# A change to a kernel

A Trainium2 kernel in Tile for eight cores. Each change is traced through the code before it is run; then its result is given, and at the end why.

## The inputs

From the reference program:

~~~python
D_MODEL = 1024
BATCH = 1
SEQ = 512
DEPTH = 1
MIX_WIDTH = 256
CONV_K = 3
GMLP_GROUPS = 4
GMLP_CHUNK = 128
HEAD_DIM = 64
SB_HEADS = MIX_WIDTH // HEAD_DIM
FOX_HEADS = MIX_WIDTH // HEAD_DIM
Q_BLOCK = 128
N_BRANCH = 4
FFN_HIDDEN = -(-8 * D_MODEL // (3 * 256)) * 256
EPS = 1e-6
IN_SPLIT_SIZES = (MIX_WIDTH, MIX_WIDTH, MIX_WIDTH, 2 * MIX_WIDTH, MIX_WIDTH, MIX_WIDTH, MIX_WIDTH,
                  MIX_WIDTH, MIX_WIDTH, MIX_WIDTH, FOX_HEADS, N_BRANCH * D_MODEL)
N_IN = sum(IN_SPLIT_SIZES)
kernel_name = 'hybrid_gated_conv_gmlp_stickbreak_fox'
_drawn_inputs = setup_float32
def setup_float32(seed: int = 0) -> dict:
    key = jax.random.key(0)
    ks = jax.random.split(key, 16)
    f32 = jnp.float32
    nrm = lambda k, shape: jax.random.normal(k, shape, f32)
    return {
        'x': nrm(ks[0], (BATCH, SEQ, D_MODEL)),
        'norm_mix_g': 1.0 + 0.05 * nrm(ks[1], (DEPTH, D_MODEL)),
        'w_in': nrm(ks[2], (DEPTH, D_MODEL, N_IN)) * D_MODEL ** -0.5,
        'w_conv': nrm(ks[3], (DEPTH, CONV_K, MIX_WIDTH)) * CONV_K ** -0.5,
        'w_spatial': nrm(ks[4], (DEPTH, GMLP_GROUPS, GMLP_CHUNK, GMLP_CHUNK)) * GMLP_CHUNK ** -0.5,
        'b_spatial': 1.0 + 0.1 * nrm(ks[5], (DEPTH, GMLP_GROUPS, GMLP_CHUNK)),
        'gmlp_ln_g': 1.0 + 0.05 * nrm(ks[6], (DEPTH, MIX_WIDTH)),
        'gmlp_ln_b': 0.02 * nrm(ks[7], (DEPTH, MIX_WIDTH)),
        'fox_q_norm_g': 1.0 + 0.05 * nrm(ks[8], (DEPTH, HEAD_DIM)),
        'fox_k_norm_g': 1.0 + 0.05 * nrm(ks[9], (DEPTH, HEAD_DIM)),
        'fox_forget_b': 2.0 + 0.5 * nrm(ks[10], (DEPTH, FOX_HEADS)),
        'w_branch': nrm(ks[11], (DEPTH, N_BRANCH, MIX_WIDTH, D_MODEL)) * MIX_WIDTH ** -0.5,
        'w_out': nrm(ks[12], (DEPTH, D_MODEL, D_MODEL)) * D_MODEL ** -0.5,
        'norm_ffn_g': 1.0 + 0.05 * nrm(ks[13], (DEPTH, D_MODEL)),
        'w_ffn_in': nrm(ks[14], (DEPTH, D_MODEL, 2 * FFN_HIDDEN)) * D_MODEL ** -0.5,
        'w_ffn_out': nrm(ks[15], (DEPTH, FFN_HIDDEN, D_MODEL)) * FFN_HIDDEN ** -0.5,
    }
def setup_float32(seed=0):
    import zlib
    import numpy as np
    out = dict(_drawn_inputs(seed))
    spreads = {}
    factors = {'gmlp_ln_g': 5.007,
     'gmlp_ln_b': 8.0,
     'fox_q_norm_g': 8.0,
     'fox_k_norm_g': 7.116,
     'b_spatial': 2.746,
     'norm_ffn_g': 2.722}
    for name, (base, spread) in spreads.items():
        noise = np.random.default_rng([zlib.crc32(name.encode()), seed]).standard_normal(out[name].shape)
        drawn = base * np.exp(spread * noise) if base else spread * noise
        out[name] = __import__('jax').numpy.asarray(drawn.astype(out[name].dtype))
    for name, factor in factors.items():
        out[name] = (out[name] * factor).astype(out[name].dtype)
    return out
def setup_inputs():
    return {k: jnp.asarray(v).astype(jnp.bfloat16) for k, v in setup_float32(0).items()}
~~~

## The kernel

This version passes the check below.

~~~python
import ml_dtypes
import numpy as np
import concourse.bass as bass
from concourse import mybir
from concourse.libnrt import PhysicalAddress
from concourse.replica_groups import get_dma_mask_from_physical, logical_to_physical_core_id
ALL = ("core_a", "core_b", "hbm")
PAIR = ("core_a", "core_b")
BF = mybir.dt.bfloat16
F32 = mybir.dt.float32
SL = BF
ACT = mybir.ActivationFunctionType
OP = mybir.AluOpType
AX = mybir.AxisListType
ET = mybir.EngineType
P = 128
NIN = 6916
HID = 2816
EPS = 1e-6
NEG = -1e30
def input_shard_spec():
    return {
        "w_conv": (None, None, ALL),
        "w_spatial": (None, PAIR, None, None),
        "b_spatial": (None, PAIR, None),
        "gmlp_ln_g": (None, ALL),
        "gmlp_ln_b": (None, ALL),
        "fox_forget_b": (None, PAIR),
        "w_branch": (None, None, None, ALL),
        "w_out": (None, None, ALL),
        "norm_ffn_g": (None, ALL),
        "w_ffn_out": (None, None, ALL),
    }
def _masks():
    p = np.arange(P)[:, None]
    j = np.arange(P)[None, :]
    masks = np.zeros((2, P, 1536), np.float32)
    for s in range(2):
        slot = (s, 3 - s)
        col = 0
        for kb in range(4):
            for a in range(2):
                if kb >= 2 and a == 0:
                    continue
                masks[s, :, col:col + P] = np.where(kb * P + p < slot[a] * P + j, 0.0, NEG)
                col += P
        for a, n in ((0, 2), (1, 4)):
            for kb in range(n):
                masks[s, :, col:col + P] = np.where(kb * P + j <= slot[a] * P + p, 0.0, NEG)
                col += P
    return masks.astype(ml_dtypes.bfloat16)
def kernel(tc, ins, outs):
    nc = tc.nc
    out = outs[0]
    mask_d = nc.inline_tensor(_masks(), name="mask_tab")
    pid_s = nc.sync.partition_id()
    pid_a = nc.scalar.partition_id()
    pid_v = nc.vector.partition_id()
    V_, S_, G_, T_ = nc.vector, nc.scalar, nc.gpsimd, nc.tensor
    with (
        tc.sbuf_pool(name="sb", bufs=1) as sb,
        tc.psum_pool(name="ps", bufs=1) as ps,
    ):
        def st(shape, dt, name):
            return sb.tile(shape, dt, name=name)
        def pt(shape, dt, name, bank):
            return ps.tile(shape, dt, name=name, tag=f"bank{bank}", bufs=1)
        def mm(o, l, r, start=False, stop=False):
            T_.matmul(out=o, lhsT=l, rhs=r, start=start, stop=stop, skip_group_check=True)
        r_st = st([P, 8, 8], F32, "r_st")
        r_cv = st([P, 8, P], BF, "r_cv")
        r_gm = st([P, 8, P], BF, "r_gm")
        V2 = st([P, 4, P], BF, "V2")
        r_y = st([P, 8, 256], BF, "r_y")
        r_mg = [st([P, 8, P], BF, "r_mga"), st([P, 8, P], BF, "r_mgb"), st([P, 8, 256], BF, "r_mg1")]
        r_h = [st([P, 8, 256], BF, f"r_h{i}") for i in range(2)]
        r_ss = [st([P, 8, 2], F32, f"r_ss{i}") for i in range(2)]
        r_hid = [[st([P, 8, 256], BF, f"r_hid{i}_0"), st([P, 8, 256], BF, f"r_hid{i}_1"), st([P, 4, 384], BF, f"r_hid{i}_2")] for i in range(2)]
        r_o = [st([P, 8, P], BF, f"r_o{i}") for i in range(4)]
        shared = [r_st, V2, r_cv, r_gm, r_y, *r_mg, *r_h, *r_ss, *r_hid[0], *r_hid[1], *r_o]
        with (
            tc.collective(replica_groups=[list(range(8))], shared_outs=[t[:] for t in shared], sems=len(shared) + 2) as cc,
            tc.manual_schedule(engines={ET.PE, ET.Activation, ET.DVE, ET.Pool, ET.SP}),
        ):
            sems = {id(t): s for t, s in zip(shared, cc.sems)}
            sem_hb, sem_own = cc.sems[len(shared):]
            def send(dst, src, pattern="R p f -> S p R f", sem=None, **kw):
                sem = sem or sems[id(dst)]
                inc = cc.remote_dma_broadcast_einops(dst[:], src, remote_sem=sem, repeat=pattern, **kw)
                cc.wait_inc(sem, inc, acquire=[dst[:]])
            def first_engines(mask, n):
                bits = [1 << b for b in range(mask.bit_length()) if mask >> b & 1]
                assert len(bits) >= n
                return sum(bits[:n])
            def route(arm, to):
                phys = [logical_to_physical_core_id(arm.logical - arm.logical % 8 + q) for q in (arm.logical % 8, to)]
                pa = PhysicalAddress.from_phys(phys[1])
                return {"pid": pa.pnc, "routing_id": pa.rid, "dma_engine_mask": first_engines(get_dma_mask_from_physical(*phys), 8), "local_sem": sem_own}
            def gather0(dst, src):
                sem = sems[id(dst)]
                S_.copy(out=dst[:, 0, :], in_=src)
                for arm in tc.SwitchCoreId([ET.Pool], n=128):
                    r = arm.logical % 8
                    if r == 0:
                        cc.wait_inc(sem, 7 * 8, acquire=[dst[:]])
                    else:
                        cc.remote_dma(dst[:, r, :], src, remote_sem=sem, **route(arm, 0))
                        cc.wait_inc(sem_own, 8, acquire_for_writing=[src])
            vq = st([P, 2, P], BF, "vq")
            def place_v():
                V2f = V2[:].rearrange("p c d -> p (c d)")
                S_.copy(out=V2f[:, bass.ds(s_a, P)], in_=vq[:, 0, :])
                S_.copy(out=V2f[:, bass.ds(384 - s_a, P)], in_=vq[:, 1, :])
            def swap_v():
                S_.copy(out=vq[:], in_=tk1[0][:])
                for arm in tc.SwitchCoreId([ET.Pool], n=128):
                    r = arm.logical % 8
                    for a in range(2):
                        c = r % 2 if a == 0 else 3 - r % 2
                        cc.remote_dma(V2[:, c, :], vq[:, a, :], remote_sem=sems[id(V2)], **route(arm, r ^ 1))
                cc.wait_inc(sem_own, 16, acquire_for_writing=[vq[:]])
                cc.wait_inc(sems[id(V2)], 16, acquire=[V2[:]])
            ROWS = {"pattern": "R (i a) f -> S (R i) a f", "sizes": {"a": 8}}
            dma = nc.sync.dma_start
            x = ins["x"][0]
            w_in = ins["w_in"][0].rearrange("(k p) n -> p k n", p=P)
            xt = [st([P, 1024], BF, f"x{c}") for c in range(4)]
            Wqk = st([P, 8, 128], BF, "Wqk")
            Wt = st([P, 8, 256], BF, "Wt")
            Wu = st([P, 8, 66], BF, "Wu")
            Wc = st([P, 8, 96], BF, "Wc")
            Wg = st([P, 8, 4, P], BF, "Wg")
            h64 = (pid_s // 2) * 64
            r32 = pid_s * 32
            def ldx(c):
                dma(out=xt[c][:], in_=x[c * P:(c + 1) * P, :])
            def ldw(t, c0, off, n):
                dma(out=t[:, :, c0:c0 + n], in_=w_in[:, :, bass.ds(off, n)])
            def ldg(n):
                dma(out=Wg[:, :, n, :], in_=w_in[:, :, bass.ds(pid_s * P + (2820 + 1024 * n), P)])
            def ld(shape, name, src):
                t = st(shape, BF, name)
                dma(out=t[:], in_=src)
                return t
            nmg = st([8, P], BF, "nmg")
            hold = {BF: st([1, 2], BF, "holdb"), F32: st([1, 2], F32, "holdf")}
            def after(t):
                dma(out=hold[t.dtype][:], in_=t[0:1, 0:2])
            for i in range(2):
                dma(out=xt[0][:, 512 * i:512 * i + 512], in_=x[0:P, 512 * i:512 * i + 512])
            ldx(1)
            dma(out=nmg[:], in_=ins["norm_mix_g"][0].rearrange("(k p) -> k p", p=P))
            ldx(2)
            ldx(3)
            ldw(Wqk, 64, h64 + 1536, 64)
            ldw(Wt, 64, h64 + 2304, 64)
            ldw(Wu, 64, pid_s // 2 + 2816, 1)
            ldw(Wu, 32, r32 + 1024, 32)
            ldw(Wu, 0, r32 + 768, 32)
            ldw(Wqk, 0, h64 + 1280, 64)
            ldw(Wt, 0, h64 + 2048, 64)
            mask = st([P, 1536], BF, "mask")
            mrow = mask_d[bass.ds(pid_s % 2, 1), :, :].rearrange("o p f -> p (o f)")
            dma(out=mask[:, 0:768], in_=mrow[:, 0:768])
            bfg = ld([P, 1], "bfg", ins["fox_forget_b"][:, :].partition_broadcast(P))
            qg = ld([64, 1], "qg", ins["fox_q_norm_g"][:, :].rearrange("o t -> t o"))
            wconv = ld([32, 3], "wconv", ins["w_conv"][0].rearrange("k c -> c k"))
            kg = ld([64, 1], "kg", ins["fox_k_norm_g"][:, :].rearrange("o t -> t o"))
            for i, j in ((2, 0), (3, 3)):
                ldw(Wt, 64 * i, h64 + (1792 + 256 * j), 64)
            dma(out=mask[:, 768:1536], in_=mrow[:, 768:1536])
            for i in range(3):
                ldw(Wc, 32 * i, r32 + 256 * i, 32)
            ldg(0)
            wsp = ld([P, P], "wsp", ins["w_spatial"][0, 0])
            lng = ld([P, 32], "lng", ins["gmlp_ln_g"][:, :].partition_broadcast(P))
            lnb = ld([P, 32], "lnb", ins["gmlp_ln_b"][:, :].partition_broadcast(P))
            ldg(1)
            bsp = ld([P, P], "bsp", ins["b_spatial"][0].partition_broadcast(P))
            gff = ld([P, 1], "gff", ins["norm_ffn_g"][:, :].rearrange("o t -> t o"))
            ident = st([P, P], BF, "ident")
            ones = st([P, P], BF, "ones")
            nones = st([P, P], BF, "nones")
            negtri = st([P, P], BF, "negtri")
            tri = st([P, P], BF, "tri")
            ident2 = st([P, P], BF, "ident2")
            nhalf = st([P, 8], F32, "nhalf")
            wrm = st([P, 512], BF, "wrm")
            def sel(o, i, op, base, cm, step):
                G_.affine_select(out=o, in_=i, compare_op=op, fill=0.0, base=base, pattern=[[step, P]], channel_multiplier=cm)
            G_.memset(ones[:], 1.0)
            V_.memset(wrm[:], 0.0)
            sel(ident[:], ones[:], OP.is_equal, 0, 1, -1)
            G_.memset(nhalf[:], -0.5)
            G_.memset(nones[:], -1.0)
            sel(negtri[:], nones[:], OP.is_ge, 0, 1, -1)
            sel(tri[:], ones[:], OP.is_ge, 0, -1, 1)
            qfT = st([66, 256], BF, "qfT")
            qgf = st([66, 1], F32, "qgf")
            G_.memset(qgf[64:66, :], 1.0)
            xh = [st([P, 8, 258], BF, f"xh{i}") for i in range(2)]
            xq = st([P, 8, 256], BF, "xq")
            G_.memset(xh[0][:, :, 0:2], 0.0)
            def xn(c, n=P):
                return xh[c // 2][:, :, 2 + c % 2 * P + P - n:2 + c % 2 * P + P]
            xc = st([P, 130], F32, "xc")
            kgf = st([66, 1], F32, "kgf")
            G_.memset(kgf[64:66, :], 1.0)
            def warm(n):
                wps = pt([P, 512], F32, "wps", 0)
                for _ in range(n):
                    mm(wps[:], wrm[:, 0:P], wrm[:], True, True)
            warm(8)
            kT = st([66, 512], BF, "kT")
            qT = st([66, 256], BF, "qT")
            V_.memset(kT[64:66, :], 0.0)
            V_.memset(qT[64:66, :], 0.0)
            junk = st([1, 4], F32, "junk")
            s_a = (pid_a % 2) * P
            s_v = (pid_v % 2) * P
            V_.tensor_copy(out=junk[:, 2:3], in_=wrm[0:1, bass.ds(s_v, 1)])
            S_.activation(out=junk[:, 1:2], in_=wrm[0:1, 0:1], func=ACT.Softplus)
            S_.copy(out=junk[:, 0:1], in_=wrm[0:1, bass.ds(s_a, 1)])
            ssx = st([P, 4], F32, "ssx")
            msx = st([P, 5], F32, "msx")
            rsx = st([P, 4], F32, "rsx")
            xs = [st([P, 1024], BF, f"xs{c}") for c in range(4)]
            ssy = st([P, 2], F32, "ssy")
            for c in range(4):
                sq = sb.tile([P, 1024], BF, name="sqx", bufs=2)
                w = 512 if c < 2 else 1024
                S_.activation(out=sq[:, 0:w], in_=xt[c][:, 0:w], func=ACT.Square, accum_out=ssx[:, c:c + 1])
                if c < 2:
                    sqy = sb.tile([P, 512], BF, name="sqy", bufs=2)
                    V_.scalar_tensor_tensor(out=sqy[:], in0=xt[c][:, 512:1024], scalar=1.0, in1=xt[c][:, 512:1024], op0=OP.mult, op1=OP.mult, accum_out=ssy[:, c:c + 1])
                if c == 0:
                    G_.tensor_scalar(out=msx[:, 4:5], in0=ssx[:, 0:1], scalar1=1024 * EPS, scalar2=None, op0=OP.add)
                    V_.tensor_tensor(out=msx[:, 0:1], in0=msx[:, 4:5], in1=ssy[:, 0:1], op=OP.add)
                elif c == 1:
                    G_.tensor_scalar(out=msx[:, c:c + 1], in0=ssx[:, c:c + 1], scalar1=ssy[:, c:c + 1], scalar2=1024 * EPS, op0=OP.add, op1=OP.add)
                else:
                    G_.tensor_scalar(out=msx[:, c:c + 1], in0=ssx[:, c:c + 1], scalar1=1024 * EPS, scalar2=None, op0=OP.add)
                G_.tensor_tensor(out=rsx[:, c:c + 1], in0=msx[:, c:c + 1], in1=nhalf[:, 0:1], op=OP.pow)
            Wup = st([P, 8, 2, 16], BF, "Wup")
            Wcp = st([P, 3, 8, 2, 16], BF, "Wcp")
            idp = st([32, 2, 16], BF, "idp")
            def perm(o, i):
                G_.tensor_copy(out=o, in_=i)
            tps = [None] * 4
            ND = 6
            def xscale(c):
                (G_ if c == 3 else V_).tensor_scalar(out=xs[c][:], in0=xt[c][:], scalar1=rsx[:, c:c + 1], scalar2=32.0, op0=OP.mult, op1=OP.mult)
            def tp(c):
                tps[c] = (pt([P, ND, P], BF, f"tpd{c}", 1 + c % 2), pt([P, 8 - ND, P], BF, f"tpa{c}", 5 + 2 * (c % 2)))
                for k in range(8):
                    o = tps[c][0][:, k, :] if k < ND else tps[c][1][:, k - ND, :]
                    T_.transpose(out=o, in_=xs[c][:, k * P:(k + 1) * P], identity=ident[:])
            def evac(c):
                V_.tensor_tensor(out=xn(c)[:, 0:ND, :], in0=tps[c][0][:], in1=gmx[:, 0:ND].unsqueeze(2).to_broadcast([P, ND, P]), op=OP.mult)
                for k in range(ND, 8):
                    S_.activation(out=xn(c)[:, k, :], in_=tps[c][1][:, k - ND, :], func=ACT.Copy, scale=gmx[:, k:k + 1])
            qk = [pt([P, 256], F32, "qk0", 3), pt([P, 256], F32, "qk1", 4)]
            uvc = pt([P, 267], F32, "uvc", 6)
            uvf = uvc[:, 0:264].rearrange("p (b e) -> p b e", e=33)
            def chunk(c):
                return lambda k: xn(c)[:, k, :]
            def query(a):
                return lambda k: xq[:, k, a * P:(a + 1) * P]
            def g1(o, *halves):
                for k in range(8):
                    for n, (w, r) in enumerate(halves):
                        mm(o[64 * n:64 * n + 64, :], Wqk[:, k, 64 * w:64 * w + 64], r(k), k == 0, k == 7)
            def gu(c):
                for k in range(8):
                    mm(uvf[:, 4 + c, :], xn(c)[:, k, :], Wu[:, k, 32:65], k == 0, k == 7)
            def gut():
                for k in range(8):
                    for c in range(4):
                        mm(uvf[32 * c:32 * c + 32, 0:4, 0:32], Wup[:, k].rearrange("p a i -> p (a i)"), xn(c)[:, k, :].rearrange("p (a b) -> p a b", a=4), k == 0, k == 7)
            tk0 = [None, None]
            tk1 = [None]
            def g2(a):
                tk1[0] = tk1[0] or pt([P, 2, 128], F32, "tk1", 2)
                for k in range(8):
                    mm(tk1[0][:, a, :], xq[:, k, a * P:(a + 1) * P], Wt[:, k, P:256], k == 0, k == 7)
            def gf(i, j, w, l):
                tk0[i] = tk0[i] or pt([P, 3, 64], F32, f"tk0{i}", i)
                for k in range(8):
                    mm(tk0[i][:, j, :], l(k), Wt[:, k, 64 * w:64 * w + 64], k == 0, k == 7)
            gmp = pt([P, 8], BF, "gmp", 4)
            T_.transpose(out=gmp[:], in_=nmg[:], identity=ident[0:8, 0:8])
            gmx = st([P, 8], F32, "gmx")
            V_.tensor_copy(out=gmx[:], in_=gmp[:])
            xscale(0)
            tp(0)
            xscale(1)
            warm(1)
            evac(0)
            tp(1)
            gf(0, 0, 1, chunk(0))
            xscale(2)
            evac(1)
            tp(2)
            gf(0, 1, 1, chunk(1))
            xscale(3)
            evac(2)
            S_.copy(out=xq[:, :, 0:P], in_=xh[0][:, :, bass.ds(2 + s_a, P)])
            gu(0)
            tp(3)
            g1(qk[0][:, 0:P], (1, chunk(0)), (1, chunk(1)))
            gu(1)
            G_.tensor_copy(out=xh[1][:, :, 0:2], in_=xh[0][:, :, 256:258])
            perm(Wup[:], Wu[:, :, 0:32].rearrange("p k (i a) -> p k a i", a=2))
            perm(idp[:], ident[0:32, 0:32].rearrange("p (i a) -> p a i", a=2))
            nbf = st([P, 1], F32, "nbf")
            G_.tensor_scalar(out=nbf[:], in0=bfg[:], scalar1=-1.0, scalar2=None, op0=OP.mult)
            G_.tensor_scalar(out=qgf[0:64, :], in0=qg[:], scalar1=1.0, scalar2=None, op0=OP.mult)
            G_.tensor_scalar(out=kgf[0:64, :], in0=kg[:], scalar1=8.0, scalar2=None, op0=OP.mult)
            gf(0, 2, 1, chunk(2))
            gu(2)
            evac(3)
            V_.tensor_copy(out=xq[:, :, P:256], in_=xh[1][:, :, bass.ds(130 - s_v, P)])
            V_.tensor_copy(out=kT[0:64, 0:P], in_=qk[0][0:64, 0:P])
            sqf = st([P, 6, 64], F32, "sqf")
            ssf = st([P, 6], F32, "ssf")
            msf = st([P, 6], F32, "msf")
            rsf = st([P, 6], F32, "rsf")
            kn = st([P, 4, 66], BF, "kn")
            qn = st([P, 2, 66], BF, "qn")
            G_.memset(qn[:, :, 64:66], 1.0)
            def fnorm(i):
                j = slice(3 * i, 3 * i + 3)
                S_.activation(out=sqf[:, j, :], in_=tk0[i][:], func=ACT.Square)
                V_.tensor_reduce(out=ssf[:, j], in_=sqf[:, j, :], axis=AX.X, op=OP.add)
                V_.tensor_scalar(out=msf[:, j], in0=ssf[:, j], scalar1=64 * EPS, scalar2=None, op0=OP.add)
                G_.tensor_tensor(out=rsf[:, j], in0=msf[:, j], in1=nhalf[:, 0:3], op=OP.pow)
            def fscale(o, i, j, n):
                V_.tensor_tensor(out=o, in0=tk0[i][:, j:j + n, :], in1=rsf[:, 3 * i + j:3 * i + j + n].unsqueeze(2).to_broadcast([P, n, 64]), op=OP.mult)
            gu(3)
            gf(1, 0, 1, chunk(3))
            gut()
            for c in range(4):
                mm(uvc[32 * c:32 * c + 32, 264:267], idp[:].rearrange("p a i -> p (a i)"), wconv[:], True)
            fnorm(0)
            spf = st([P, 4], F32, "spf")
            sph = st([P, 2, 4], BF, "sph")
            uv = st([P, 8, 32], F32, "uv")
            usq = st([P, 8, 32], F32, "usq")
            S_.activation(out=spf[:].unsqueeze(2), in_=uvf[:, 4:8, 32:33], func=ACT.Softplus, bias=nbf[:], scale=-1.0)
            V_.tensor_copy(out=sph[:, 0, :], in_=spf[:])
            V_.tensor_tensor(out=sph[:, 1, :], in0=spf[:], in1=sph[:, 0, :], op=OP.subtract)
            wcf = st([P, 3], F32, "wcf")
            S_.copy(out=wcf[:], in_=uvc[:, 264:267])
            S_.copy(out=uv[:], in_=uvf[:, :, 0:32])
            S_.activation(out=usq[:], in_=uvf[:, :, 0:32], func=ACT.Square)
            g1(qk[0][:, P:256], (0, query(0)), (1, chunk(2)))
            g1(qk[1][:, 0:P], (0, query(1)), (1, chunk(3)))
            S_.mul(out=qT[0:64, 0:P], in_=qk[0][0:64, P:256], mul=0.125)
            V_.tensor_copy(out=kT[0:64, P:384], in_=qk[0][64:128, :])
            S_.mul(out=qT[0:64, P:256], in_=qk[1][0:64, 0:P], mul=0.125)
            V_.tensor_copy(out=kT[0:64, 384:512], in_=qk[1][64:128, 0:P])
            V_.scalar_tensor_tensor(out=usq[:], in0=usq[:], scalar=1.0 / 0.044715, in1=uv[:], op0=OP.add, op1=OP.mult)
            gf(1, 1, 0, query(0))
            gf(1, 2, 0, query(1))
            fnorm(1)
            Z = [pt([P, 512], F32, "z0", 5), pt([P, 256], F32, "z1", 7)]
            zv = [Z[0][:, 0:256], Z[0][:, 256:512], Z[1][:, 0:128], Z[1][:, 128:256]]
            mm(Z[0][:, 0:128], ident[:], mask[:, 0:128], True)
            mm(Z[0][:, 256:384], ident[:], mask[:, 256:384])
            mm(Z[1][:], ident[:], mask[:, 512:768], True)
            for kb in range(4):
                mm(zv[kb], kT[:, kb * P:(kb + 1) * P], qT[:, :] if kb < 2 else qT[:, 128:256], False, True)
            spb = st([P, 768], BF, "spb")
            S_.activation(out=spb[:, 0:512], in_=Z[0][:], func=ACT.Softplus)
            S_.activation(out=spb[:, 512:768], in_=Z[1][:], func=ACT.Softplus)
            S_.activation(out=junk[:, 3:4], in_=wrm[0:1, 0:1], func=ACT.Exp)
            Cp = pt([P, 4], F32, "Cp", 3)
            for hl in range(2):
                mm(Cp[:, 0:4], tri[:], sph[:, hl, :], hl == 0)
            for c in range(3):
                for hl in range(2):
                    mm(Cp[:, c + 1:4], ones[:], sph[:, hl, c:c + 1].to_broadcast([P, 3 - c]), False, c == 2 and hl == 1)
            for j in range(3):
                perm(Wcp[:, j], Wc[:, :, 32 * j:32 * j + 32].rearrange("p k (i a) -> p k a i", a=2))
            wsm = st([P, P], BF, "wsm")
            G_.affine_select(out=wsm[:], in_=wsp[:], compare_op=OP.is_ge, fill=0.0, base=0, pattern=[[-1, P]], channel_multiplier=1)
            Cf = st([P, 4], F32, "Cf")
            V_.tensor_copy(out=Cf[:], in_=Cp[:])
            V_.tensor_copy(out=kn[:, :, 64:65], in_=Cf[:, 0:4].unsqueeze(2))
            V_.tensor_tensor(out=kn[:, :, 65:66], in0=Cf[:, 0:4].unsqueeze(2), in1=kn[:, :, 64:65], op=OP.subtract)
            fscale(kn[:, 0:3, 0:64], 0, 0, 3)
            fscale(qn[:, :, 0:64], 1, 1, 2)
            fscale(kn[:, 3:4, 0:64], 1, 0, 1)
            kfT = st([66, 512], BF, "kfT")
            kp = [None, None]
            def ktrans(i):
                kp[i] = pt([66, 256], BF, f"kp{i}", 3 + i)
                for c in range(2):
                    T_.transpose(out=kp[i][:, c * P:(c + 1) * P], in_=kn[:, 2 * i + c, :], identity=ident[:])
            g2(0)
            sv = [spb[:, 0:256], spb[:, 256:512], spb[:, 512:640], spb[:, 640:768]]
            for kb in range(4):
                mm(zv[kb], negtri[:], sv[kb], False, True)
            mm(zv[0], nones[:], sv[1], False, True)
            for o, i in ((0, 2), (0, 3), (1, 2), (1, 3)):
                mm(zv[o][:, 128:256], nones[:], sv[i], False, True)
            mm(zv[2], nones[:], sv[3], False, True)
            ktrans(0)
            S_.activation(out=kfT[:, 0:256], in_=kp[0][:], func=ACT.Copy, scale=kgf[:])
            qp = pt([66, 256], BF, "qp", 0)
            for a in range(2):
                T_.transpose(out=qp[:, a * P:(a + 1) * P], in_=qn[:, a, :], identity=ident[:])
            ktrans(1)
            V_.tensor_scalar(out=qfT[:], in0=qp[:], scalar1=qgf[:], scalar2=None, op0=OP.mult)
            V_.tensor_scalar(out=kfT[:, 256:512], in0=kp[1][:], scalar1=kgf[:], scalar2=None, op0=OP.mult)
            ge2 = st([P, 8, 32], F32, "ge2")
            gl = st([P, 8, 32], F32, "gl")
            vst = st([P, 2, 4], F32, "vst")
            vsq = st([P, 4, 32], F32, "vsq")
            wsb = st([P, 768], BF, "wsb")
            L = [None, None]
            pr = [st([P, 256], BF, "pr0"), st([P, 512], BF, "pr1")]
            mx = st([P, 2], F32, "mx")
            sm = st([P, 2], F32, "sm")
            ri = st([P, 2], F32, "ri")
            def flogits(a, bank):
                n = 256 * (a + 1)
                L[a] = pt([P, n], F32, f"l{a}", bank)
                mm(L[a][:, n - 256:n], ident[:], mask[:, 768 + 512 * a:1024 + 512 * a], True)
                mm(L[a][:], qfT[:, a * P:(a + 1) * P], kfT[:, 0:n], False, True)
            vstf = vst[:].rearrange("p a c -> p (a c)")
            def fmax(a):
                V_.tensor_reduce(out=mx[:, a:a + 1], in_=L[a][:], axis=AX.X, op=OP.max, negate=True)
            def fexp(a):
                S_.activation(out=pr[a][:], in_=L[a][:], func=ACT.Exp, bias=mx[:, a:a + 1], accum_out=sm[:, a:a + 1])
            def fdiv(a):
                V_.reciprocal(out=ri[:, a:a + 1], in_=sm[:, a:a + 1])
                V_.tensor_scalar(out=pr[a][:], in0=pr[a][:], scalar1=ri[:, a:a + 1], scalar2=None, op0=OP.mult)
            wsT = st([P, P], BF, "wsT")
            PT = st([P, 6, P], BF, "PT")
            cc_ = st([P, 130], F32, "cc_")
            cva = st([P, P], F32, "cva")
            y = st([P, 256], BF, "y")
            ygT = st([P, P], BF, "ygT")
            ycv = st([P, P], BF, "ycv")
            gt = [st([P, 512], BF, f"gt{n}") for n in range(4)]
            gp = [[None] * 4 for _ in range(2)]
            def gate_mm(n, i, bank, ks=range(8)):
                if ks[0] == 0:
                    gp[i][n] = pt([P, 256], F32, "gp", bank)
                for k in ks:
                    mm(gp[i][n][:], Wg[:, k, n, :], xh[i][:, k, 2:258], k == 0, k == 7)
            def gate_act(n, i):
                S_.activation(out=gt[n][:, 256 * i:256 * i + 256], in_=gp[i][n][:], func=ACT.Tanh, scale=0.5)
            g2(1)
            flogits(0, 6)
            flogits(1, 3)
            swap_v()
            S_.activation(out=ge2[:], in_=usq[:], func=ACT.Tanh, scale=0.7978845608028654 * 0.044715)
            fmax(0)
            fmax(1)
            fexp(0)
            V_.scalar_tensor_tensor(out=gl[:, 4:8, :], in0=ge2[:, 4:8, :], scalar=1.0, in1=uv[:, 4:8, :], op0=OP.add, op1=OP.mult)
            G_.tensor_tensor(out=vsq[:], in0=gl[:, 4:8, :], in1=gl[:, 4:8, :], op=OP.mult)
            S_.activation(out=wsb[:, 0:512], in_=Z[0][:], func=ACT.Exp)
            V_.tensor_reduce(out=vst[:, 0, :], in_=gl[:, 4:8, :], axis=AX.X, op=OP.add)
            fexp(1)
            fdiv(0)
            V_.tensor_reduce(out=vst[:, 1, :], in_=vsq[:], axis=AX.X, op=OP.add)
            send(r_st, vstf)
            S_.activation(out=wsb[:, 512:768], in_=Z[1][:], func=ACT.Exp)
            V_.scalar_tensor_tensor(out=gl[:, 0:4, :], in0=ge2[:, 0:4, :], scalar=1.0, in1=uv[:, 0:4, :], op0=OP.add, op1=OP.mult)
            fdiv(1)
            PTa = pt([P, 3, P], BF, "PTa", 5)
            cvc = pt([P, 130], F32, "cvc", 0)
            cvx = pt([P, 130], F32, "cvx", 1)
            cvb = pt([P, P], F32, "cvb", 4)
            def cproj(o, j, n):
                for k in range(8):
                    for c in range(4):
                        mm(o[32 * c:32 * c + 32, :], Wcp[:, j, k].rearrange("p a i -> p (a i)"), xn(c, n)[:, k, :], k == 0, k == 7)
            cproj(cvx[:], 2, 130)
            cproj(cvc[:], 1, 130)
            cproj(cvb[:], 0, 128)
            gate_mm(0, 0, 2, range(4))
            S_.copy(out=cc_[:], in_=cvc[:])
            place_v()
            V_.tensor_tensor(out=xc[:], in0=cvx[:], in1=cc_[:], op=OP.mult)
            vs8 = st([P, 8], F32, "vs8")
            mu = st([P, 4], F32, "mu")
            mu2 = st([P, 4], F32, "mu2")
            var = st([P, 4], F32, "var")
            rsv = st([P, 4], F32, "rsv")
            vn = st([P, 4, 32], F32, "vn")
            vnb = st([P, 4, 32], BF, "vnb")
            bc = [P, 4, 32]
            T_.transpose(out=PTa[:, 2, :], in_=wsm[:], identity=ident[:])
            for kb in range(2):
                T_.transpose(out=PTa[:, kb, :], in_=pr[0][:, kb * P:(kb + 1) * P], identity=ident[:])
            PTb = pt([P, 4, P], BF, "PTb", 3)
            for kb in range(4):
                T_.transpose(out=PTb[:, kb, :], in_=pr[1][:, kb * P:(kb + 1) * P], identity=ident[:])
            S_.copy(out=PT[:, 0:2, :], in_=PTa[:, 0:2, :])
            V_.tensor_copy(out=PT[:, 2:6, :], in_=PTb[:])
            S_.mul(out=cva[:], in_=xc[:, 0:128], mul=wcf[:, 0:1])
            S_.copy(out=wsT[:], in_=PTa[:, 2, :])
            V_.scalar_tensor_tensor(out=cva[:], in0=xc[:, 1:129], scalar=wcf[:, 1:2], in1=cva[:], op0=OP.mult, op1=OP.add)
            V_.scalar_tensor_tensor(out=cva[:], in0=xc[:, 2:130], scalar=wcf[:, 2:3], in1=cva[:], op0=OP.mult, op1=OP.add)
            V_.tensor_reduce(out=vs8[:], in_=r_st[:].rearrange("p r c -> p c r"), axis=AX.X, op=OP.add)
            V_.tensor_scalar(out=mu[:], in0=vs8[:, 0:4], scalar1=1.0 / 256, scalar2=None, op0=OP.mult)
            V_.scalar_tensor_tensor(out=mu2[:], in0=vs8[:, 0:4], scalar=1.0 / 65536, in1=vs8[:, 0:4], op0=OP.mult, op1=OP.mult)
            V_.scalar_tensor_tensor(out=var[:], in0=vs8[:, 4:8], scalar=1.0 / 256, in1=mu2[:], op0=OP.mult, op1=OP.subtract)
            V_.tensor_scalar(out=var[:], in0=var[:], scalar1=0.0, scalar2=4 * EPS, op0=OP.max, op1=OP.add)
            G_.tensor_tensor(out=rsv[:], in0=var[:], in1=nhalf[:, 0:4], op=OP.pow)
            gate_mm(0, 0, 2, range(4, 8))
            wv = [wsb[:, 0:256], wsb[:, 256:512], wsb[:, 512:640], wsb[:, 640:768]]
            ysb_p = pt([P, 256], F32, "ysb_p", 7)
            yfx_p = pt([P, 256], F32, "yfx_p", 6)
            for kb in range(4):
                sl = slice(0, 256) if kb < 2 else slice(128, 256)
                mm(ysb_p[0:64, sl], V2[:, kb, 0:64], wv[kb], kb == 0, kb == 3)
                mm(yfx_p[64:128, sl], V2[:, kb, 64:128], PT[:, kb:kb + 3:2, :] if kb < 2 else PT[:, kb + 2, :], kb == 0, kb == 3)
            gate_act(0, 0)
            S_.copy(out=y[0:64, :], in_=ysb_p[0:64, :])
            V_.tensor_copy(out=y[64:128, :], in_=yfx_p[64:128, :])
            send(r_y, y[:])
            V_.tensor_tensor(out=vn[:], in0=gl[:, 4:8, :], in1=mu[:].unsqueeze(2).to_broadcast(bc), op=OP.subtract)
            V_.tensor_tensor(out=vn[:], in0=vn[:], in1=lng[:].unsqueeze(1).to_broadcast(bc), op=OP.mult)
            V_.tensor_tensor(out=vn[:], in0=vn[:], in1=rsv[:].unsqueeze(2).to_broadcast(bc), op=OP.mult)
            V_.tensor_tensor(out=vnb[:].rearrange("p c (a i) -> p c i a", a=2), in0=vn[:].rearrange("p c (i a) -> p c i a", a=2),
                             in1=lnb[:].rearrange("p (i a) -> p i a", a=2).unsqueeze(1).to_broadcast([P, 4, 16, 2]), op=OP.add)
            V_.tensor_tensor(out=ycv[:], in0=cva[:], in1=cvb[:], op=OP.mult)
            send(r_cv, ycv[:], "R (q i) f -> S (R i) q f", sizes={"q": 8})
            gate_mm(1, 0, 0, range(4))
            mxp = pt([P, P], F32, "mxp", 3)
            mm(mxp[:], ident[:], bsp[:], True)
            mm(mxp[:], vnb[:].rearrange("p c e -> p (c e)"), wsT[:], False, True)
            V_.scalar_tensor_tensor(out=ygT[:], in0=mxp[:], scalar=0.5, in1=gl[:, 0:4, :].rearrange("p a b -> p (a b)"), op0=OP.mult, op1=OP.mult)
            send(r_gm, ygT[:], "R (q i) f -> S (R i) q f", sizes={"q": 8})
            gate_mm(1, 0, 0, range(4, 8))
            gate_act(1, 0)
            ldg(2)
            after(mx)
            ldg(3)
            wbr = ins["w_branch"][0]
            wb01 = st([P, 2, 2, P], BF, "wb01")
            wb23 = st([P, 4, P], BF, "wb23")
            after(vstf)
            for n in range(2):
                dma(out=wb23[64 * n:64 * n + 64, :, :], in_=wbr[2 + n].rearrange("(h p) d -> p h d", p=64))
            for n in range(2):
                dma(out=wb01[:, n, :, :], in_=wbr[n].rearrange("(p j) d -> p j d", j=2))
            xsl = st([P, 4, P], BF, "xsl")
            wfi_d = ins["w_ffn_in"][0].rearrange("(k p) n -> p k n", p=P)
            wfi = st([P, 8, 2, 352], BF, "wfi")
            def ldf(g, kh):
                dma(out=wfi[:, 4 * kh:4 * kh + 4, g, :], in_=wfi_d[:, 4 * kh:4 * kh + 4, bass.ds(pid_s * 352 + g * HID, 352)])
            after(ycv)
            wo = st([P, 8, P], BF, "wo")
            dma(out=wo[:], in_=ins["w_out"][0].rearrange("(p a) d -> p a d", a=8))
            ldf(0, 0)
            ldf(0, 1)
            gate_mm(2, 0, 7)
            gate_act(2, 0)
            gate_mm(3, 0, 5)
            gate_act(3, 0)
            br = [[None] * 4 for _ in range(2)]
            def branch(i, n):
                bp = br[i][n] = pt([P, 256], F32, f"br{n}", (4, 3)[n])
                for a in range(2):
                    mm(bp[:], wb01[:, n, a, :], (r_cv, r_gm)[n][:, 4 * i + a:4 * i + 4:2, :], a == 0, a == 1)
            def branch23(i):
                for n in (2, 3):
                    br[i][n] = pt([P, 256], F32, f"br{n}", n - 1)
                for b in range(2):
                    s = b if i == 0 else 1 - b
                    for h in range(4):
                        for n in (2, 3):
                            ro = slice(64 * n - 128, 64 * n - 64)
                            mm(br[i][n][:, b * P:(b + 1) * P], wb23[ro, h, :], r_y[ro, 2 * h + s, i * P:(i + 1) * P], h == 0, h == 3)
            mg = [st([P, P], BF, "mga"), st([P, P], BF, "mgb"), st([P, 256], BF, "mg1")]
            for t in r_o:
                G_.memset(t[:].bitcast(F32), 0.0)
            gfh = st([P, 1], F32, "gfh")
            G_.tensor_scalar(out=gfh[:], in0=gff[:], scalar1=0.5, scalar2=None, op0=OP.mult)
            G_.tensor_tensor(out=ident2[:], in0=ident[:], in1=ident[:], op=OP.add)
            def combine(i, order):
                sl = slice(256 * i, 256 * i + 256)
                pn = [sb.tile([P, 256], BF, name=f"pn{n}", bufs=2) for n in range(4)]
                acc = pn[order[0]]
                for n in order:
                    V_.scalar_tensor_tensor(out=pn[n][:], in0=gt[n][:, sl], scalar=1.0, in1=br[i][n][:], op0=OP.add, op1=OP.mult)
                    if n == order[3]:
                        break
                    if n != order[0]:
                        V_.tensor_tensor(out=acc[:], in0=acc[:], in1=pn[n][:], op=OP.add)
                for j in ((0, 1) if i == 0 else (2,)):
                    cs = (slice(0, P), slice(P, 256), slice(0, 256))[j]
                    V_.tensor_tensor(out=mg[j][:], in0=acc[:, cs], in1=pn[order[3]][:, cs], op=OP.add)
                    send(r_mg[j], mg[j][:], **ROWS)
            branch23(0)
            branch(0, 0)
            branch(0, 1)
            combine(0, (2, 3, 0, 1))
            wfo_d = ins["w_ffn_out"][0].rearrange("(r q) d -> q r d", q=352)
            wfo01 = st([P, 2, 8, P], BF, "wfo01")
            wfo = [wfo01[:, 0], wfo01[:, 1], st([P, 6, P], BF, "wfo2")]
            def ldo(r):
                dma(out=wfo01[16 * r:16 * r + 16].rearrange("i t a d -> i t (a d)"), in_=wfo_d[0:256, r, :].rearrange("(t i a) d -> i t (a d)", t=2, a=8))
            def ldo2(r):
                dma(out=wfo[2][16 * r:16 * r + 16, :, :], in_=wfo_d[256:352, r, :].rearrange("(a i) d -> i a d", a=6))
            after(mg[1])
            ldf(1, 0)
            hb = st([P, 512], BF, "hb")
            R = [st([P, 384], F32, f"R{i}") for i in range(2)]
            hps = [None] * 3
            hgs = [None] * 3
            hsq = [st([P, 256], BF, f"hs{i}") for i in range(2)]
            WP = ((0, 0, P), (0, P, P), (1, 0, 256))
            def wres(j):
                i, c0, n = WP[j]
                hps[j] = pt([P, n], F32, "hp", (6, 7, 6)[j])
                for c in range(n // P):
                    mm(hps[j][:, c * P:(c + 1) * P], xsl[:, 2 * i + c0 // P + c, :], ident2[:], c == 0)
            def wout(j):
                i, c0, n = WP[j]
                hp = hps[j]
                for k in range(8):
                    mm(hp[:], wo[:, k, :], r_mg[j][:, k, :], False, k == 7)
                hg = hgs[j] = st([P, n], BF, f"hg{j}")
                V_.tensor_scalar(out=hg[:], in0=hp[:], scalar1=gfh[:], scalar2=None, op0=OP.mult)
                send(r_h[i][:, :, c0:c0 + n], hg[:], sem=sem_hb if j == 1 else sems[id(r_h[i])])
                S_.activation(out=hsq[i][:, c0:c0 + n], in_=hp[:], func=ACT.Square, scale=0.5)
                S_.mul(out=hb[:, 256 * i + c0:256 * i + c0 + n], in_=hp[:], mul=0.5)
            def wss(i):
                ssp = pt([P, 2], F32, "ssp", 7)
                for c in range(2):
                    mm(ssp[:, c:c + 1], hsq[i][:, c * P:(c + 1) * P], ones[:, 0:1], True, True)
                sse = sb.tile([P, 2], F32, name="sse", bufs=2)
                V_.tensor_copy(out=sse[:], in_=ssp[:])
                send(r_ss[i], sse[:])
            def rnorm(i):
                ssh = sb.tile([P, 2], F32, name="ssh", bufs=2)
                rsh = sb.tile([P, 2], F32, name="rsh", bufs=2)
                rhl = sb.tile([P, 2, 2], BF, name="rhl", bufs=2)
                V_.tensor_reduce(out=ssh[:], in_=r_ss[i][:].rearrange("p r c -> p c r"), axis=AX.X, op=OP.add)
                V_.tensor_scalar(out=ssh[:], in0=ssh[:], scalar1=1024 * EPS, scalar2=None, op0=OP.add)
                G_.tensor_tensor(out=rsh[:], in0=ssh[:], in1=nhalf[:, 0:2], op=OP.pow)
                return rsh, rhl
            def rsplit(rsh, rhl):
                V_.tensor_scalar(out=rhl[:, 0, :], in0=rsh[:], scalar1=32.0, scalar2=None, op0=OP.mult)
                V_.scalar_tensor_tensor(out=rhl[:, 1, :], in0=rsh[:], scalar=32.0, in1=rhl[:, 0, :], op0=OP.mult, op1=OP.subtract)
                return rhl
            Rps = [None, None]
            def rbcast(i, rhl):
                Rp = Rps[i] = Rps[i] or pt([P, 384], F32, "Rp", 5)
                for c in range(2):
                    for hl in range(2):
                        mm(Rp[:, c * P:(c + 1) * P], rhl[:, hl, c:c + 1].to_broadcast([P, P]), ident[:], hl == 0, hl == 1)
            def rbcast2(i, rhl):
                Rp = Rps[i] = Rps[i] or pt([P, 384], F32, "Rp", 5)
                for hl in range(2):
                    for q in range(4):
                        mm(Rp[32 * q:32 * q + 32, 256:384], rhl[:, hl, q % 2:q % 2 + 1].to_broadcast([P, 32]), ident[:], hl == 0, hl == 1)
            def rcopy(i, a, b):
                S_.copy(out=R[i][:, a:b], in_=Rps[i][:, a:b])
            nfp = [0]
            def fbank():
                nfp[0] += 1
                return pt([P, 384], F32, "fp", (0, 1, 3, 4, 2)[nfp[0] % 5])
            def ffn_mm(i, t, g, c0=0, n=256, fp=None):
                fp = fp or fbank()
                for k in range(8):
                    mm(fp[:, c0:c0 + n], wfi[:, k, g, 128 * t:128 * t + 128], r_h[i][:, k, c0:c0 + n], k == 0, k == 7)
                return fp
            def ffn_a(i):
                fp = fbank()
                for k in range(8):
                    mm(fp[:, 0:256], wfA[:, k, :], r_h[i][:, k, :], k == 0, k == 7)
                return fp
            def ffn_b(i, fp):
                for k in range(8):
                    for q in range(4):
                        mm(fp[32 * q:32 * q + 32, 256:384], wfi[:, k, q // 2, 320:352], r_h[i][:, k, (q % 2) * P:(q % 2 + 1) * P], k == 0, k == 7)
            def ffn_g(i, t, fp):
                w = (slice(0, P), slice(0, 256)) if t < 2 else (slice(0, 64), slice(0, 384))
                ga = sb.tile([P, 384], F32, name="ga", bufs=3)
                sl = sb.tile([P, 384], SL, name="sl", bufs=3)
                V_.tensor_tensor(out=ga[w], in0=fp[w], in1=R[i][w], op=OP.mult)
                S_.activation(out=sl[w], in_=ga[w], func=ACT.Silu)
                return w, sl
            def ffn_u(i, t, fp, w, sl):
                ur = sb.tile([P, 384], SL, name="ur", bufs=3)
                V_.tensor_tensor(out=ur[w], in0=fp[:, 0:256] if t < 2 else fp[64:128, :], in1=R[i][w], op=OP.mult)
                hid = st([P, 256] if t < 2 else [64, 384], BF, f"hid{i}{t}")
                V_.tensor_tensor(out=hid[:], in0=ur[w], in1=sl[w], op=OP.mult)
                send(r_hid[i][t], hid[:], **(ROWS if t < 2 else {"pattern": "R (a i) f -> S (R i) a f", "sizes": {"a": 4}}))
            for c in range(4):
                S_.copy(out=xsl[:, c, :], in_=xt[c][:, bass.ds(pid_a * P, P)])
            wfA = st([P, 8, P], BF, "wfA")
            def wfa(g):
                S_.copy(out=wfA[:, :, 64 * g:64 * g + 64], in_=wfi[:, :, g, 256:320])
            for n, bank in ((0, 0), (1, 5), (2, 0)):
                gate_mm(n, 1, bank)
                gate_act(n, 1)
            for j in range(2):
                wres(j)
                wout(j)
            wfa(0)
            after(hgs[1])
            ldf(1, 1)
            for r in range(8):
                ldo2(r)
            for r in range(8):
                ldo(r)
            branch23(1)
            branch(1, 1)
            branch(1, 0)
            wss(0)
            wres(2)
            gate_mm(3, 1, 5)
            gate_act(3, 1)
            wfa(1)
            S_.activation(out=junk[:, 3:4], in_=wrm[0:1, 0:1], func=ACT.Silu)
            combine(1, (2, 1, 0, 3))
            fps = {}
            sgs = {}
            def ffg(i, t):
                fps[i, t, 0] = ffn_mm(i, t, 0)
            def ffa(i, t):
                sgs[i, t] = ffn_g(i, t, fps[i, t, 0])
            def ffu(i, t):
                fps[i, t, 1] = ffn_mm(i, t, 1)
            def ff2a(i):
                fps[i, 2, 0] = fps[i, 2, 1] = ffn_a(i)
            def ff2b(i):
                ffn_b(i, fps[i, 2, 0])
            def ffb(i, t):
                ffn_u(i, t, fps[i, t, 1], *sgs[i, t])
            rhl0 = rsplit(*rnorm(0))
            for c0 in (0, P):
                for t in range(2):
                    fps[0, t, 0] = ffn_mm(0, t, 0, c0, P, fps.get((0, t, 0)))
            ffu(0, 0)
            rbcast(0, rhl0)
            rcopy(0, 0, 256)
            ffa(0, 0)
            ffa(0, 1)
            wout(2)
            ff2a(0)
            ff2b(0)
            rbcast2(0, rhl0)
            rcopy(0, 256, 384)
            wss(1)
            ffb(0, 0)
            rn1 = rnorm(1)
            ffa(0, 2)
            ffu(0, 1)
            rhl1 = rsplit(*rn1)
            ffb(0, 1)
            ffb(0, 2)
            ff2a(1)
            ff2b(1)
            rbcast2(1, rhl1)
            rbcast(1, rhl1)
            rcopy(1, 0, 384)
            ffg(1, 0)
            ffa(1, 2)
            ffa(1, 0)
            ffg(1, 1)
            ffa(1, 1)
            ov = out[0].rearrange("(c p) (r d) -> c p r d", p=P, d=P)
            op_ = [None] * 4
            def ffo(c, t):
                if t == 2:
                    op_[c] = pt([P, P], F32, f"op{c}", (6, 5, 1, 7)[c])
                    mm(op_[c][:], hb[:, c * P:(c + 1) * P], ident[:], True)
                rh, tk = r_hid[c // 2][t], c % 2
                for r in range(8 if t < 2 else 6):
                    l = rh[:, r, tk * P:(tk + 1) * P] if t < 2 or r < 4 else rh[:, 2 * tk + r - 4, 256:384]
                    mm(op_[c][:], l, wfo[t][:, r, :])
            def fin(c):
                fo = sb.tile([P, P], BF, name="fo", bufs=4)
                S_.copy(out=fo[:], in_=op_[c][:])
                gather0(r_o[c], fo[:])
                dma(out=ov[c], in_=r_o[c][:])
            ffu(1, 0)
            ffb(1, 2)
            ffb(1, 0)
            ffu(1, 1)
            ffb(1, 1)
            for c in range(4):
                for t in (2, 0, 1):
                    ffo(c, t)
                fin(c)
~~~

## The check

Each version is built for the chip and then run in the instruction-level simulator with its race detector on. The run must end, and the outputs must be finite and agree with the reference within bounds. A version can fail by a data race, a semaphore race, a deadlock, NaN or inf, wrong values, a read of memory that it has not written, or a refusal by the build. The simulator fills memory that was never written with NaN and refuses most reads of bytes that still belong to an earlier tile. Tile gives a tile its slot at its first write; tiles of one tag take their slots in the order in which the code first writes them, while other ready work may be reordered; a deadlock over slots is found when the kernel is built.

## Change 1, to the kernel above

~~~diff
--- before.py
+++ after.py
@@ -469,8 +469,10 @@
             V_.tensor_reduce(out=vst[:, 1, :], in_=vsq[:], axis=AX.X, op=OP.add)
             send(r_st, vstf)
             S_.activation(out=wsb[:, 512:768], in_=Z[1][:], func=ACT.Exp)
-            V_.scalar_tensor_tensor(out=gl[:, 0:4, :], in0=ge2[:, 0:4, :], scalar=1.0, in1=uv[:, 0:4, :], op0=OP.add, op1=OP.mult)
             fdiv(1)
+            ldg(2)
+            after(mx)
+            ldg(3)
             PTa = pt([P, 3, P], BF, "PTa", 5)
             cvc = pt([P, 130], F32, "cvc", 0)
             cvx = pt([P, 130], F32, "cvx", 1)
@@ -494,6 +496,12 @@
             vn = st([P, 4, 32], F32, "vn")
             vnb = st([P, 4, 32], BF, "vnb")
             bc = [P, 4, 32]
+            V_.tensor_reduce(out=vs8[:], in_=r_st[:].rearrange("p r c -> p c r"), axis=AX.X, op=OP.add)
+            G_.tensor_scalar(out=var[:], in0=vs8[:, 4:8], scalar1=256.0, scalar2=65536 * 4 * EPS, op0=OP.mult, op1=OP.add)
+            G_.tensor_tensor(out=mu2[:], in0=vs8[:, 0:4], in1=vs8[:, 0:4], op=OP.mult)
+            G_.tensor_tensor(out=var[:], in0=var[:], in1=mu2[:], op=OP.subtract)
+            G_.tensor_scalar(out=var[:], in0=var[:], scalar1=65536 * 4 * EPS, scalar2=None, op0=OP.max)
+            G_.tensor_tensor(out=rsv[:], in0=var[:], in1=nhalf[:, 0:4], op=OP.pow)
             T_.transpose(out=PTa[:, 2, :], in_=wsm[:], identity=ident[:])
             for kb in range(2):
                 T_.transpose(out=PTa[:, kb, :], in_=pr[0][:, kb * P:(kb + 1) * P], identity=ident[:])
@@ -506,12 +514,11 @@
             S_.copy(out=wsT[:], in_=PTa[:, 2, :])
             V_.scalar_tensor_tensor(out=cva[:], in0=xc[:, 1:129], scalar=wcf[:, 1:2], in1=cva[:], op0=OP.mult, op1=OP.add)
             V_.scalar_tensor_tensor(out=cva[:], in0=xc[:, 2:130], scalar=wcf[:, 2:3], in1=cva[:], op0=OP.mult, op1=OP.add)
-            V_.tensor_reduce(out=vs8[:], in_=r_st[:].rearrange("p r c -> p c r"), axis=AX.X, op=OP.add)
-            V_.tensor_scalar(out=mu[:], in0=vs8[:, 0:4], scalar1=1.0 / 256, scalar2=None, op0=OP.mult)
-            V_.scalar_tensor_tensor(out=mu2[:], in0=vs8[:, 0:4], scalar=1.0 / 65536, in1=vs8[:, 0:4], op0=OP.mult, op1=OP.mult)
-            V_.scalar_tensor_tensor(out=var[:], in0=vs8[:, 4:8], scalar=1.0 / 256, in1=mu2[:], op0=OP.mult, op1=OP.subtract)
-            V_.tensor_scalar(out=var[:], in0=var[:], scalar1=0.0, scalar2=4 * EPS, op0=OP.max, op1=OP.add)
-            G_.tensor_tensor(out=rsv[:], in0=var[:], in1=nhalf[:, 0:4], op=OP.pow)
+            S_.mul(out=cva[:], in_=xc[:, 0:128], mul=wcf[:, 0:1])
+            S_.copy(out=wsT[:], in_=PTa[:, 2, :])
+            V_.scalar_tensor_tensor(out=cva[:], in0=xc[:, 1:129], scalar=wcf[:, 1:2], in1=cva[:], op0=OP.mult, op1=OP.add)
+            V_.scalar_tensor_tensor(out=cva[:], in0=xc[:, 2:130], scalar=wcf[:, 2:3], in1=cva[:], op0=OP.mult, op1=OP.add)
+            V_.scalar_tensor_tensor(out=gl[:, 0:4, :], in0=ge2[:, 0:4, :], scalar=1.0, in1=uv[:, 0:4, :], op0=OP.add, op1=OP.mult)
             gate_mm(0, 0, 2, range(4, 8))
             wv = [wsb[:, 0:256], wsb[:, 256:512], wsb[:, 512:640], wsb[:, 640:768]]
             ysb_p = pt([P, 256], F32, "ysb_p", 7)
@@ -524,24 +531,24 @@
             S_.copy(out=y[0:64, :], in_=ysb_p[0:64, :])
             V_.tensor_copy(out=y[64:128, :], in_=yfx_p[64:128, :])
             send(r_y, y[:])
+            V_.tensor_tensor(out=ycv[:], in0=cva[:], in1=cvb[:], op=OP.mult)
+            send(r_cv, ycv[:], "R (q i) f -> S (R i) q f", sizes={"q": 8})
+            V_.tensor_scalar(out=mu[:], in0=vs8[:, 0:4], scalar1=1.0 / 256, scalar2=None, op0=OP.mult)
             V_.tensor_tensor(out=vn[:], in0=gl[:, 4:8, :], in1=mu[:].unsqueeze(2).to_broadcast(bc), op=OP.subtract)
-            V_.tensor_tensor(out=vn[:], in0=vn[:], in1=lng[:].unsqueeze(1).to_broadcast(bc), op=OP.mult)
+            V_.scalar_tensor_tensor(out=vn[:], in0=vn[:], scalar=256.0, in1=lng[:].unsqueeze(1).to_broadcast(bc), op0=OP.mult, op1=OP.mult)
             V_.tensor_tensor(out=vn[:], in0=vn[:], in1=rsv[:].unsqueeze(2).to_broadcast(bc), op=OP.mult)
             V_.tensor_tensor(out=vnb[:].rearrange("p c (a i) -> p c i a", a=2), in0=vn[:].rearrange("p c (i a) -> p c i a", a=2),
                              in1=lnb[:].rearrange("p (i a) -> p i a", a=2).unsqueeze(1).to_broadcast([P, 4, 16, 2]), op=OP.add)
-            V_.tensor_tensor(out=ycv[:], in0=cva[:], in1=cvb[:], op=OP.mult)
-            send(r_cv, ycv[:], "R (q i) f -> S (R i) q f", sizes={"q": 8})
             gate_mm(1, 0, 0, range(4))
+            gate_mm(1, 0, 0, range(4, 8))
+            gate_act(1, 0)
+            gate_mm(2, 0, 7, range(4))
             mxp = pt([P, P], F32, "mxp", 3)
             mm(mxp[:], ident[:], bsp[:], True)
             mm(mxp[:], vnb[:].rearrange("p c e -> p (c e)"), wsT[:], False, True)
             V_.scalar_tensor_tensor(out=ygT[:], in0=mxp[:], scalar=0.5, in1=gl[:, 0:4, :].rearrange("p a b -> p (a b)"), op0=OP.mult, op1=OP.mult)
             send(r_gm, ygT[:], "R (q i) f -> S (R i) q f", sizes={"q": 8})
-            gate_mm(1, 0, 0, range(4, 8))
-            gate_act(1, 0)
-            ldg(2)
-            after(mx)
-            ldg(3)
+            gate_mm(2, 0, 7, range(4, 8))
             wbr = ins["w_branch"][0]
             wb01 = st([P, 2, 2, P], BF, "wb01")
             wb23 = st([P, 4, P], BF, "wb23")
@@ -560,7 +567,6 @@
             dma(out=wo[:], in_=ins["w_out"][0].rearrange("(p a) d -> p a d", a=8))
             ldf(0, 0)
             ldf(0, 1)
-            gate_mm(2, 0, 7)
             gate_act(2, 0)
             gate_mm(3, 0, 5)
             gate_act(3, 0)
~~~

### Trace

**Step 1. The diff in order.**
- Hunk 1: the `gl[:, 0:4, :]` write leaves its place before `fdiv(1)`. `ldg(2)`, `after(mx)`, `ldg(3)` enter after it, touching Wg planes 2 and 3, `hold[F32]` and the SP queue.
- Hunk 2: the `vs8` reduce moves up, before the transposes. `var`, `mu2`, `rsv` are now computed by five Pool instructions in a scaled form.
- Hunk 3: the old statistics lines go. A second copy of the `cva` chain and of the `wsT` copy appears (SBUF `cva`, `wsT`; PSUM bank 5 read), then the `gl[:, 0:4, :]` write.
- Hunk 4: `ycv` and its send precede the vn chain. `mu` is computed there. The lng multiply gains 256.0. `gate_mm(1,0,0,range(4,8))`, `gate_act(1,0)` and `gate_mm(2,0,7,range(4))` come before `mxp`. `gate_mm(2,0,7,range(4,8))` follows the r_gm send, and the old loads go.
- Hunk 5: the whole `gate_mm(2,0,7)` is removed; `gate_act(2,0)` stays.

**Step 2. The earlier loads.** `ldg(2)` writes `Wg[:, :, 2, :]` and `ldg(3)` writes `Wg[:, :, 3, :]`. Wg is a bufs=1 tile written once per plane; planes 0 and 1 were loaded much earlier, and each plane is a disjoint 128-element run in every k. No reader of plane 2 or 3 stands before the loads, since the first is now `gate_mm(2,0,7,range(4))` in hunk 4. `after(mx)` reads `mx[0:1, 0:2]`. Both columns exist, because `fmax(0)` and `fmax(1)` precede `fexp`. The next F32 hold is `after(vstf)`, in the same order as before, and its WAW on `hold[F32]` is a tracked dependence. SP waits for DVE's fmax, which needs no later load. No cycle forms.

**Step 3. Who supplies r_st to the moved reduce?** `send(r_st, vstf)` ends in `cc.wait_inc(sem, inc, acquire=[dst[:]])` on Pool, and stands before the moved `V_.tensor_reduce(out=vs8[:], ...)`. The acquire names r_st, so DVE's read is ordered behind that wait. Could DVE blocking earlier hang the gang? Each core's send needs `vst` planes 0 and 1, both written by DVE ahead of the send, and vsq by Pool ahead of it. DVE work that now follows the reduce (the PTb copy, cva, y) feeds no r_st send on any core. The semaphore for r_st is its own and is waited on once. That suspicion closes on the order vst, send, reduce.

**Step 4. The Pool arithmetic.** Let S1 = vs8[0:4] and S2 = vs8[4:8].
- Old: var = max(S2/256 − S1²/65536, 0) + 4·EPS.
- New, first line: 256·S2 + 65536·4·EPS. Second: S1². Third: the difference, which is 65536·(v + 4·EPS). Fourth: max with 65536·4·EPS = 0.262.
- max(v+e, e) = max(v,0)+e, so the new value is exactly 65536 times the old in real arithmetic. Under pow −0.5, rsv is 1/256 of the old.

The rounding is of the same relative size, because the cancellation is the same one scaled by a power of two, apart from e being added earlier: 0.26 against about 1e5, a loss below one part in 1e6. The argument of pow is positive.

**Step 5. Compensation.** vn = (gl − mu)·256·lng, then times rsv: 256 · (1/256) = 1. The intermediates are near 5·256·5, finite in F32, and vn is F32. lnb is added after rsv, so it must not carry the 256, and it does not. `mu` is now written by DVE just before the subtract that reads it, from vs8, which nothing overwrites. Is the broadcast operand legal in scalar_tensor_tensor? in0 is [P,4,32] F32 and in1 is lng broadcast to the same [P,4,32]. Both are in SBUF and both start at partition 0, so the different-quadrant hazard in the Trainium skill's VectorE page does not arise. Immediate scalars are fp32.

**Step 6. Pool operand rules.** vs8, var, mu2, rsv and nhalf are all SBUF, so the ban on PSUM operands is not met. The five Pool instructions are chained (var read by the next). Each keeps partitions 0–127 aligned, so core k reads what core k wrote. Dependences are Tile's to track in any case. The shapes are [P,4] throughout.

**Step 7. The duplicated cva chain.** The retained lines are: `S_.mul(cva = xc0*w0)`, copy wsT, += xc1·w1, += xc2·w2. Does the repeat double-add? The second `S_.mul(out=cva[:], in_=xc[:, 0:128], ...)` overwrites all 128 columns, so the two following adds yield the same three-term sum once. xc and wcf are unchanged between. The ACT write of cva waits for DVE's two adds (WAR/WAW), then DVE's next add waits for ACT. Both queues keep the written order, so the waits point backwards only. wsT is rewritten from PTa slot 2 with the same bytes, and its reader, the mxp matmul, comes later.

**Step 8. Bank 5.** PTa gains a second reader. The next bank 5 tile is gp of `gate_mm(3,0,5)`, whose first write stands after that reader, so the release waits for it. PE between them needs only wsT, from ACT. ACT's second wsT copy waits behind S_.mul, which waits for DVE, which does not need bank 5. No loop.

**Step 9. gl[:, 0:4, :].** Its sole reader is the ygT line. The write now comes after cva and before `send(r_y)`, so it precedes ygT. ge2 and uv are single-write tiles, still whole. vsq and vst read only 4:8.

**Step 10. Banks 0, 7 and 3 on PE.** Gate 1: `range(4)` starts bank 0 with start at k=0, and `range(4,8)` continues it with stop at k=7. cvc in bank 0 was read by `S_.copy(out=cc_[:], ...)` before. Gate 2: `range(4)` has ks[0]=0, so it allocates gp in bank 7. The previous holder is ysb_p, whose last reader `S_.copy(out=y[0:64, :], ...)` is earlier. mxp then starts in bank 3. The Trainium skill's PSUM page says a first matmul clears bits only in its own 2 KiB bank, so bank 7's partial sum survives. `range(4,8)` has ks[0]=4, no allocation, and finishes `gp[0][2]`. In total k=0..7 is accumulated once, before `gate_act(2,0)`. mxp in bank 3 needs PTb released; its DVE copy is earlier. The next bank 7 user, hp in `wout(1)`, is after that act.

**Step 11. ACT and send order.** `gate_act(1,0)` moves ahead of mxp and needs only bank 0. `gate_act(2,0)` keeps its place after the loads. The sends stay r_y, r_cv, r_gm on Pool, each with a separate semaphore, and all cores run the same order. ycv needs cva and cvb (bank 4), both final by then; bank 4's next tile is in `branch(0,0)`. `after(ycv)` still follows ycv's write.

**Step 12. Weighing.** No new tile is added, so space is unchanged. The riskiest new access is gate 2's half-open group in bank 7 beside ysb_p and mxp; it closes with the y copy that releases ysb_p and with mxp being in bank 3. The scaling of 256 closes with `scalar=256.0`. The duplicate chain costs time only. The forecast is that the version passes.

Verdict before the run: it passes the check (chance of passing: 92 in 100).

### Result

The version passed the check.

## Why change 1 passed

A near version read memory that it had not written, or went out of bounds:

~~~text
concourse.bass_interp.WorkerFailure: Worker process crashed during simulation: 1 (exit code 1), 2 (exit code 1), 3 (exit code 1), 4 (exit code 1), 5 (exit code 1), 6 (exit code 1), 7 (exit code 1), 8 (exit code 1)
Worker 1 raised RuntimeError: Attempt to read data for sbuf tensor Wg_142 (id: 37) accessed memory that's uninitialized
(The other workers' errors are in this exception's `raised`, and on stderr.)
~~~

From that version to this one:

~~~diff
--- before.py
+++ after.py
@@ -471,4 +471,7 @@
             S_.activation(out=wsb[:, 512:768], in_=Z[1][:], func=ACT.Exp)
             fdiv(1)
+            ldg(2)
+            after(mx)
+            ldg(3)
             PTa = pt([P, 3, P], BF, "PTa", 5)
             cvc = pt([P, 130], F32, "cvc", 0)
@@ -547,7 +550,4 @@
             send(r_gm, ygT[:], "R (q i) f -> S (R i) q f", sizes={"q": 8})
             gate_mm(2, 0, 7, range(4, 8))
-            ldg(2)
-            after(mx)
-            ldg(3)
             wbr = ins["w_branch"][0]
             wb01 = st([P, 2, 2, P], BF, "wb01")
~~~

The easiest break was the read of `Wg` plane 2. The change moves the first half of gate 2 ahead of `mxp`: `gate_mm(2, 0, 7, range(4))` reads `Wg[:, k, 2, :]` for k 0 to 3, and the second half follows `send(r_gm, ...)`. `Wg` gets plane 2 only from `ldg(2)`. In the kernel before the change, `ldg(2)` stood after `gate_act(1, 0)` and ahead of the whole `gate_mm(2, 0, 7)`. Here `ldg(2)` stands after `fdiv(1)`, ahead of both halves, so each matmul has a recorded writer to wait for.

The near version had the same split but kept `ldg(2)` below `gate_mm(2, 0, 7, range(4, 8))`. All eight workers crashed; worker 1's message names `Wg_142` as read while "uninitialized". The two versions differ only in where `ldg(2)`, `after(mx)` and `ldg(3)` stand. The message does not name the reader; likely it is the first half of gate 2. The rule comes from the code order and the message: a load written after a read cannot supply that read.

The rescaled variance also holds: 65536 inside the pow gives 1/256, undone by `scalar=256.0`.

On a chip. No chip run of this version is shown, and a pass in the simulator leaves that open.

The trace in hindsight. The forecast was right. Step 2 decided it, by placing both loads before the first reader of planes 2 and 3.

Step 3, "ends in `cc.wait_inc` ... on Pool": false. That call only declares the count and holds no engine; the later read of r_st waits.
Step 6, "The five Pool instructions are chained (var read by the next)": false of the second, which computes mu2 from vs8 alone; the third reads both var and mu2.
Step 8, "PTa gains a second reader": false. The copies to PT and wsT already made two; the repeated copy is a third.
Step 8, "PE between them needs only wsT, from ACT": false. The matmuls before gate_mm(3, 0, 5) also read V2, wsb, PT and Wg, and mxp reads vnb from DVE; none of these waits for a later bank 5 tile, so no loop forms.
Step 10, "hp in `wout(1)`": false. `wres(1)` allocates and first writes it in bank 7.

Step 12 named bank 7 as the riskiest access; the near run points to Wg plane 2. The pass settles, for the simulator, the doubts on variance scaling and on the duplicated cva chain.

To carry over. When a change splits a matmul group and moves part of it earlier, find the load of each weight plane it reads and check that the load is written before the first moved read.
